# A change to a kernel

A Trainium2 kernel in Tile. Each change is traced through the code before it is run; then its result is given, and at the end why.

## The inputs

From the reference program:

~~~python
D_MODEL = 1024
BATCH = 1
SEQ = 128
DEPTH = 1
DEC_BATCH = 1
DEC_SEQ = 1024
PAST_LEN = 128
GRID_W = 64
POOL_GROUPS = 4
POOL_GROUP_WIDTH = 128
POOL_WIDTH = POOL_GROUPS * POOL_GROUP_WIDTH
POOL_WINDOWS = (2, 4, 8, 16)
LRU_WIDTH = D_MODEL
LRU_HEADS = 16
LRU_HEAD_DIM = LRU_WIDTH // LRU_HEADS
CONV_WIDTH = 4
CONV_LEFT = 2
LRU_C = 8.0
N_EXPERTS = 16
EXPERT_FF = 2048
CAPACITY_FACTOR = 2
N_MOD = 6
IN_WIDTH = POOL_WIDTH + LRU_WIDTH + 2 * D_MODEL
EPS = 1e-6
kernel_name = 'hybrid_pool_rglru_ecmoe_diffusion_step'
_drawn_inputs = setup_inputs
def setup_inputs(seed: int = 0) -> dict:
    key = jax.random.key(seed)
    ks = jax.random.split(key, 32)
    f32 = jnp.float32
    D, P, R, H, Dh, E, F = D_MODEL, POOL_WIDTH, LRU_WIDTH, LRU_HEADS, LRU_HEAD_DIM, N_EXPERTS, EXPERT_FF
    def nrm(k, shape, s):
        return jax.random.normal(k, shape, f32) * s
    a0 = jax.random.uniform(ks[19], (DEPTH, 2, R), f32, 0.9, 0.999)
    return {
        'x_prompt': nrm(ks[0], (BATCH, SEQ, D), 1.0),
        'x_sample': nrm(ks[1], (DEC_BATCH, DEC_SEQ, D), 1.0),
        'state_lru': nrm(ks[2], (DEC_BATCH, DEPTH, 2, R), 0.5),
        'c': nrm(ks[3], (DEC_BATCH, D), 1.0),
        'c_ctx': nrm(ks[4], (D,), 1.0),
        'norm1_g': 1.0 + nrm(ks[5], (DEPTH, D), 0.02),
        'norm2_g': 1.0 + nrm(ks[6], (DEPTH, D), 0.02),
        'final_g': 1.0 + nrm(ks[7], (D,), 0.02),
        'w_mod': nrm(ks[8], (DEPTH, D, N_MOD * D), 0.5 * D ** -0.5),
        'b_mod': nrm(ks[9], (DEPTH, N_MOD * D), 0.02),
        'w_in': nrm(ks[10], (DEPTH, D, IN_WIDTH), D ** -0.5),
        'pool_w': nrm(ks[11], (DEPTH, POOL_GROUPS, POOL_GROUP_WIDTH, POOL_GROUP_WIDTH), POOL_GROUP_WIDTH ** -0.5),
        'pool_scale': 1.0 + nrm(ks[12], (DEPTH, P), 0.02),
        'conv_w': nrm(ks[13], (DEPTH, CONV_WIDTH, R), CONV_WIDTH ** -0.5),
        'conv_b': nrm(ks[14], (DEPTH, R), 0.02),
        'lru_wr': nrm(ks[15], (DEPTH, 2, H, Dh, Dh), Dh ** -0.5),
        'lru_br': nrm(ks[16], (DEPTH, 2, R), 0.02),
        'lru_wi': nrm(ks[17], (DEPTH, 2, H, Dh, Dh), Dh ** -0.5),
        'lru_bi': nrm(ks[18], (DEPTH, 2, R), 0.02),
        'lru_lambda': jnp.log(a0) - jnp.log1p(-a0),
        'w_br_pool': nrm(ks[20], (DEPTH, P, D), P ** -0.5),
        'w_br_lru': nrm(ks[21], (DEPTH, R, D), R ** -0.5),
        'w_out': nrm(ks[22], (DEPTH, D, D), D ** -0.5),
        'router_w': nrm(ks[23], (DEPTH, D, E), D ** -0.5),
        'exp_w1': nrm(ks[24], (DEPTH, E, D, F), D ** -0.5),
        'exp_w3': nrm(ks[25], (DEPTH, E, D, F), D ** -0.5),
        'exp_w2': nrm(ks[26], (DEPTH, E, F, D), F ** -0.5),
    }
def setup_inputs(seed=0):
    import zlib
    import numpy as np
    out = dict(_drawn_inputs(seed))
    spreads = {}
    factors = {'state_lru': 6.698,
     'norm1_g': 3.91,
     'norm2_g': 8.0,
     'final_g': 7.812,
     'pool_scale': 8.0,
     'lru_br': 8.0,
     'lru_bi': 7.358,
     'conv_b': 3.486}
    for name, (base, spread) in spreads.items():
        noise = np.random.default_rng([zlib.crc32(name.encode()), seed]).standard_normal(out[name].shape)
        drawn = base * np.exp(spread * noise) if base else spread * noise
        out[name] = jnp.asarray(drawn.astype(out[name].dtype))
    for name, factor in factors.items():
        out[name] = (out[name] * factor).astype(out[name].dtype)
    return out
~~~

## The kernel

This version passes the check below. Parts that the changes do not touch are left out, as marked.

~~~python
from contextlib import ExitStack
import concourse.bass as bass
import concourse.tile as tile
from concourse import mybir
from concourse._compat import with_exitstack
from concourse.masks import make_identity
F32 = mybir.dt.float32
F32R = mybir.dt.float32r
BF16 = mybir.dt.bfloat16
I32 = mybir.dt.int32
U32 = mybir.dt.uint32
AF = mybir.ActivationFunctionType
OP = mybir.AluOpType
# ... lines 14 to 16 left out
P = 128
D = 1024
KD = D // P
SP = 128
SL = 1024
T = SP + SL
NT = T // P
CH = 384
NCH = T // CH
PW = 512
KP = PW // P
E = 16
FF = 2048
KF = FF // P
CAP = 128
PCAP = 16
S = CAP + PCAP
EPS = 1e-6
LW = 1161
LT = 1158
# ... lines 37 to 40 left out
def hybrid_step_kernel(ctx: ExitStack, tc: tile.TileContext, x_prompt, x_sample, state_lru, c, c_ctx,
# ... lines 42 to 45 left out
    V, A, G, PE, SY = nc.vector, nc.scalar, nc.gpsimd, nc.tensor, nc.sync
    def x_rows(i):
        return x_prompt[0] if i == 0 else x_sample[0, (i - 1) * P:i * P, :]
    const = ctx.enter_context(tc.tile_pool(name="const", bufs=1))
    dram = ctx.enter_context(tc.tile_pool(name="dram", bufs=1, space=DRAM))
    tpp = ctx.enter_context(tc.tile_pool(name="tpp", bufs=2, space=PSUM))
    ctx.enter_context(tc.manual_schedule())
    def tp_tile():
        return tpp.tile([P, 512], F32, name="tp")
    yh_d = dram.tile([KD, P, T], F32R, name="yh_d")
    yl_d = dram.tile([KD, P, T], F32R, name="yl_d")
    m_d = dram.tile([KD, P, T], F32, name="m_d")
    g2_d = dram.tile([KD, P, T], F32, name="g2_d")
    rows_d = dram.tile([8, D], F32, name="rows_d")
# ... lines 60 to 67 stand in the diff
    par_a = ini.tile([P, P], F32, name="par_a")
    par_b = ini.tile([P, P], F32, name="par_b")
    def flat(ap, n):
        return bass.AP(tensor=ap.tensor, offset=ap.offset, ap=[[P, n], [1, P]])
    IA, ofs = {}, 0
    for nm, ap, n in (("c", c, 8), ("ctx", c_ctx, 8), ("n1", norm1_g, 8), ("n2", norm2_g, 8),
                                     ("cw", conv_w, 32), ("cb", conv_b, 8), ("br", lru_br, 16),
                                     ("bi", lru_bi, 16), ("lam", lru_lambda, 16)):
        IA[nm] = ofs
        A.dma_start(par_a[ofs:ofs + n], flat(ap, n))
        ofs += n
    n_a = ofs
    IB, ofs = {}, 0
    for nm, ap, n in (("state", state_lru, 16), ("bm", b_mod, 48), ("ps", pool_scale, 4)):
        IB[nm] = ofs
        A.dma_start(par_b[ofs:ofs + n], flat(ap, n))
        ofs += n
    n_b = ofs
    ident = const.tile([P, P], F32, name="ident")
# ... lines 87 to 114 stand in the diff
    l_a = ini.tile([P, 16], F32, name="l_a")
    l_e = ini.tile([P, 16], F32, name="l_e")
    l_z = ini.tile([P, 16], F32, name="l_z")
    l_q = ini.tile([P, 16], F32, name="l_q")
    def softplus():
        A.activation(l_a, lamc, AF.Abs)
        A.activation(l_e, l_a, AF.Exp, scale=-1.0)
        V.tensor_scalar(l_z, l_e, 2.0, None, op0=OP.add)
        V.reciprocal(l_z, l_z)
        V.tensor_tensor(l_z, l_e, l_z, op=OP.mult)
        V.tensor_tensor(l_q, l_z, l_z, op=OP.mult)
# ... lines 126 to 129 left out
        V.tensor_tensor(l_a, l_a, l_z, op=OP.mult)
        V.tensor_scalar(l_e, lamc, -1.0, 0.0, op0=OP.mult, op1=OP.max)
        V.scalar_tensor_tensor(l_a, l_a, 2.0, l_e, op0=OP.mult, op1=OP.add)
        V.tensor_scalar(pk, l_a, 8.0, None, op0=OP.mult)
# ... lines 134 to 147 left out
    modc = const.tile([P, 3, 2, 16], F32, name="modc")
    s1 = const.tile([P, 2, KD], F32, name="s1")
    modcol = const.tile([P, 8, KD], F32, name="modcol")
    st_c = const.tile([P, 2, KD], F32, name="st_c")
    ss1 = const.tile([P, NT], F32, name="ss1")
    ss2 = const.tile([P, NT], F32, name="ss2")
    ss3 = const.tile([P, NT], F32, name="ss3")
    rs1, go1 = rms(ss1, "a", NT)
# ... lines 156 to 159 left out
    def acc_tile():
        return acc.tile([P, 3, 512], F32, name="a3")
    def split(raw):
        hi = wp.tile([P, 1024], F32R, name="hi")
        lo = wp.tile([P, 1024], F32R, name="lo")
        sh = list(raw.shape[1:])
        h, l = hi, lo
        if len(sh) == 2:
            h = hi[:, :sh[0] * sh[1]].rearrange("p (a b) -> p a b", a=sh[0])
            l = lo[:, :sh[0] * sh[1]].rearrange("p (a b) -> p a b", a=sh[0])
        A.copy(h, raw)
# ... lines 171 to 177 stand in the diff
        PE.matmul(out, wlo, xhi, start=False, stop=last)
    hn_hi = big.tile([P, KD, T], F32R, name="hn_hi", tag="H1")
    hn_lo = big.tile([P, KD, T], F32R, name="hn_lo", tag="H2")
    wm = w_mod[0]
    pmod = ExitStack()
    mrp = pmod.enter_context(tc.tile_pool(name="mrp", bufs=1, side="right"))
    def mod_cols(g, a0, na, mrow):
        t = tp_tile()
        for a in range(na):
            PE.transpose(t[:, 4 * a:4 * a + 4], mrow[:, a * P:(a + 1) * P], ident[:4, :4])
        tv = t[:, :4 * na].rearrange("p (a r) -> p a r", r=4)
        bm = col_b[:, IB["bm"] + g * 16 + a0:IB["bm"] + g * 16 + a0 + na]
        mtmp = mrp.tile([P, na, 2], F32, name="mtmp", bufs=2)
        V.tensor_tensor(mtmp, tv[:, :, 0:2], bm[:, :, None].to_broadcast([P, na, 2]), op=OP.add)
        V.tensor_tensor(modc[:, g, :, a0:a0 + na].rearrange("p z a -> p a z"), tv[:, :, 2:4], mtmp, op=OP.add)
# ... lines 193 to 239 stand in the diff
            dense_chunk(a3, w, kt, xh, xl, ch)
        return a3
    p0 = ExitStack()
    xsp = p0.enter_context(tc.tile_pool(name="xsp", bufs=1))
    xs = xsp.tile([P, NT, D], F32, name="xs")
    junk = xsp.tile([P, D], F32, name="junk")
    wraw = []
    def load_wm(q):
        r = xsp.tile([P, 1024], F32, name="wraw", bufs=7)
        SY.dma_start(r, wm[(q // 2) * P:(q // 2 + 1) * P, (q % 2) * 1024:(q % 2 + 1) * 1024])
        wraw.append(r)
    def load_x(i):
        SY.dma_start(xs[:, i, :], x_rows(i))
# ... lines 253 to 293 stand in the diff
        if n % 2:
            V.tensor_copy(mrow[:, n * 512:(n + 1) * 512], src)
        else:
            A.copy(mrow[:, n * 512:(n + 1) * 512], src)
    mod_cols(0, 0, 16, mrow)
# ... lines 299 to 319 stand in the diff
    spl.pop(("v", 0))
    spl.pop(("v", 1))
    softplus()
# ... lines 323 to 329 stand in the diff
    for a, b in ((0, 2), (LL, LL + 2), (1156, LW)):
        G.memset(vpad[:, a:b], 0.0)
    graw = lp.tile([P, 4, P], F32, name="graw")
    G.memset(graw, 0.0)
    LR = {}
# ... lines 335 to 341 stand in the diff
        A.copy(vpad[:, 132:132 + 256], a3[:, 0, SP:CH])
        A.copy(vpad[:, 388:388 + 768].rearrange("p (a b) -> p a b", a=2), a3[:, 1:3, :CH])
    def conv(j):
        vc = lp.tile([P, LT], F32, name="vc", bufs=2)
        V.tensor_scalar(vc, vpad[:, 2:2 + LT], ca("cw", 16 + j), ca("cb", j), op0=OP.mult, op1=OP.add)
        for k, o in ((0, 0), (1, 1), (3, 3)):
            V.scalar_tensor_tensor(vc, vpad[:, o:o + LT], ca("cw", 8 * k + j), vc, op0=OP.mult, op1=OP.add)
        vhi = lp.tile([P, LT], F32R, name="vhi")
        vlo = lp.tile([P, LT], F32R, name="vlo")
        V.tensor_copy(vhi, vc)
        G.tensor_tensor(vlo, vc, vhi.bitcast(F32), op=OP.subtract)
        ghi = lp.tile([P, 4, P], F32R, name="ghi")
        glo = lp.tile([P, 4, P], F32R, name="glo")
        V.tensor_copy(ghi, graw)
        V.tensor_tensor(glo, graw, ghi.bitcast(F32), op=OP.subtract)
        if j + 1 < KD:
            load_gates(j + 1)
        LR[j] = (vc, vhi, vlo, ghi, glo)
    def gates(j):
        vc, vhi, vlo, ghi, glo = LR[j]
        gt = []
        for m in range(4):
            a3 = acc_tile()
# ... lines 365 to 371 stand in the diff
        tt = []
        for z in range(2):
            t = lp.tile([P, LT], F32, name="lt", bufs=2)
            A.activation(t, gt[z], AF.Tanh, scale=pk[:, 8 * z + j:8 * z + j + 1])
# ... lines 376 to 389 stand in the diff
                o, aa, uu = (t[:, a:b] for t in (tt[z], gt[z], gt[2 + z]))
                if z:
                    o, aa, uu = o[:, ::-1], aa[:, ::-1], uu[:, ::-1]
                V.tensor_tensor_scan(o, aa, uu, init, op0=OP.mult, op1=OP.add)
# ... lines 394 to 400 stand in the diff
            V.tensor_copy(yh[:, o:o + n], tt[0][:, a:b])
            G.tensor_tensor(yl[:, o:o + n], tt[0][:, a:b], yh[:, o:o + n].bitcast(F32), op=OP.subtract)
        G.dma_start(yh_d[j], yh)
        G.dma_start(yl_d[j], yl)
    ppk = ExitStack()
    pdp = ExitStack()
    pyh = ExitStack()
    PADL = 16 * 80
# ... lines 409 to 419 stand in the diff
        pool_sb["icp"] = icp = pp.tile([P, 4, P], F32, name="icp")
        for g, w in enumerate(WINDOWS):
            for t, n in ((icl, GW), (icp, P)):
                G.memset(t[:, g, :], 1.0 / w)
                for q in range(w // 2):
                    G.memset(t[:, g, q:q + 1], 1.0 / (q + w // 2))
                for q in range(n - w // 2 + 1, n):
                    G.memset(t[:, g, q:q + 1], 1.0 / (n - q + w // 2))
        pwr = pp.tile([P, 4, P], F32, name="pwr", tag="ph")
        G.dma_start(pwr, pool_w[0].rearrange("g c d -> c g d"))
        pool_sb["pwh"] = pwh = pp.tile([P, 4, P], F32R, name="pwh")
        pool_sb["pwl"] = pwl = pp.tile([P, 4, P], F32R, name="pwl")
        V.tensor_copy(pwh, pwr)
        V.tensor_tensor(pwl, pwr, pwh.bitcast(F32), op=OP.subtract)
    def pool_evac(g, a3):
        pp, ppad = pool_sb["pool"], pool_sb["pad"]
# ... lines 436 to 442 left out
        bufs = [pp.tile([P, PADT], F32, name=f"pw{i}") for i in range(2)]
# ... lines 444 to 453 left out
        V.tensor_tensor(pll, cl, icb, op=OP.mult)
        V.tensor_tensor(pll, pll, lat, op=OP.subtract)
# ... lines 456 to 458 left out
        plo = pp.tile([P, T], F32R, name="plo")
        V.tensor_copy(ph, pl)
        V.tensor_tensor(plo, pl, ph.bitcast(F32), op=OP.subtract)
        pool_sb[g] = (pl, ph, plo)
    def pool_mm(g):
        pl, ph, plo = pool_sb[g]
        a3 = acc_tile()
        for ch in range(NCH):
            cs = slice(ch * CH, (ch + 1) * CH)
            mm3(a3[:, ch, :CH], pool_sb["pwh"][:, g, :], pool_sb["pwl"][:, g, :], ph[:, cs], plo[:, cs], True, True)
# ... lines 469 to 485 stand in the diff
            V.scalar_tensor_tensor(modcol[:, 2 + z, :], modc[:, 2, z, :8], 1.0, col_a[:, IA["n2"]:IA["n2"] + KD],
                                   op0=OP.add, op1=OP.mult)
            V.tensor_copy(modcol[:, 4 + z, :], modc[:, 1, z, 8:])
            V.tensor_copy(modcol[:, 6 + z, :], modc[:, 2, z, 8:])
        t = tp_tile()
        PE.transpose(t[:64, :P], modcol.rearrange("p a b -> p (a b)"), ident)
        mr = mrp.tile([64, P], F32, name="mr", bufs=1)
        A.copy(mr, t[:64, :P])
        SY.dma_start(rows_d.rearrange("r (j q) -> (r j) q", q=P), mr)
    def gate_evac(a3):
        g = sgp.tile([P, T], F32, name="sg")
        A.activation(g.rearrange("p (a b) -> p a b", a=3), a3[:, :, :CH], AF.Sigmoid)
# ... lines 498 to 508 stand in the diff
            v_evac(va[1])
# ... lines 510 to 522 stand in the diff
                cs = slice(ch * CH, (ch + 1) * CH)
                G.dma_start(y_lo[:, :, cs], yl_d[:, :, cs].rearrange("k p t -> p k t"))
# ... lines 525 to 533 stand in the diff
            a3 = dense(w, KP, pool_sb["yh"], pool_sb["yl"])
        elif kind == "bl":
            a3 = acc_tile()
            hi, lo = w
            for ch in range(NCH):
                cs = slice(ch * CH, (ch + 1) * CH)
                for k in range(KD):
                    PE.matmul(a3[:, ch, :CH], hi[:, k, :], y_hi[:, k, cs], start=k == 0, stop=False)
                    PE.matmul(a3[:, ch, :CH], lo[:, k, :], y_hi[:, k, cs], start=False, stop=False)
            for ch in range(NCH):
                cs = slice(ch * CH, (ch + 1) * CH)
                for k in range(KD):
                    PE.matmul(a3[:, ch, :CH], hi[:, k, :], y_lo[:, k, cs], start=False, stop=k == KD - 1)
        else:
            a3 = dense(w, KD, hn_hi, hn_lo)
        for f in late:
            f()
        late = []
# ... lines 552 to 565 stand in the diff
                y_hi = yhp.tile([P, KD, T], F32R, name="y_hi")
                for k in range(KD):
                    G.dma_start(y_hi[:, k, :], yh_d[k])
        elif kind == "g2":
            A.dma_start(g2_d[j], gate_evac(a3))
            gates(j)
        elif kind == "bp":
            gv = g1s[j].rearrange("p (a b) -> p a b", a=3)
            V.tensor_tensor(gv, gv, a3[:, :, :CH], op=OP.mult)
            G.dma_start(m_d[j], g1s.pop(j))
# ... lines 576 to 592 left out
    wop = pyh.enter_context(tc.tile_pool(name="wop", bufs=1, reuse_waits="tile"))
# ... lines 594 to 601 left out
    for k in range(KD):
        for h in range(2):
            hs = slice(h * 512, (h + 1) * 512)
            A.copy(wo_hi[:, k, hs], wos[k][:, hs])
            (G if k % 4 == 3 else V).tensor_tensor(wo_lo[:, k, hs], wos[k][:, hs], wo_hi[:, k, hs].bitcast(F32),
                                                   op=OP.subtract)
        if k + 4 < KD:
            wos.append(raw_tile())
            SY.dma_start(wos[k + 4], w_out[0, (k + 4) * P:(k + 5) * P, :])
    pmod.close()
    wstk.close()
# ... lines 613 to 619 stand in the diff
        return bass.AP(tensor=rows_d.tensor, offset=rows_d.offset + r * D, ap=[[0, P], [1, D]])
    rw = tk.tile([P, KD, E], F32, name="rw", bufs=1)
    SY.dma_start(rw, router_w[0].rearrange("(k p) e -> p k e", p=P))
    g1r = [tk.tile([P, D], F32, name=f"g1r{z}", bufs=1) for z in range(2)]
    mrows = {}
    def load_mrows(z):
        mrows[z] = (tk.tile([P, D], F32, name="s2r", bufs=1), tk.tile([P, D], F32, name="t2r", bufs=1))
        SY.dma_start(mrows[z][0], row(2 + z))
        SY.dma_start(mrows[z][1], row(4 + z))
    for z in range(2):
# ... lines 630 to 632 left out
    def project(i, h):
        z = 1 if i else 0
        hs = slice(h * 512, (h + 1) * 512)
# ... lines 636 to 646 left out
        PE.matmul(out, xhi, whi, start=first, stop=False)
        PE.matmul(out, xlo, whi, start=False, stop=False)
        PE.matmul(out, xhi, wlo, start=False, stop=last)
    hns = {}
    def norm2(i):
        z = 1 if i else 0
        x2 = x2s[i]
        hn = tk.tile([P, D], F32, name="hn", bufs=2)
        A.activation(hn, x2, AF.Square, accum_out=ss2[:, i:i + 1])
        go2(slice(i, i + 1))
        V.scalar_tensor_tensor(hn, x2, rs2[:, i:i + 1], mrows[z][0], op0=OP.mult, op1=OP.mult)
        V.tensor_tensor(hn, hn, mrows[z][1], op=OP.add)
# ... lines 659 to 686 left out
    for i, h in steps:
        project(i, h)
        if h == 1:
            if done:
                router(done.pop())
            norm2(i)
            done.append(i)
    router(done.pop())
    ptk.close()
    pw.close()
    pyh.close()
    pdp.close()
# ... lines 699 to 705 stand in the diff
    V.tensor_reduce(mx, lg, axis=AX.X, op=OP.add)
    V.reciprocal(mx, mx)
    V.tensor_tensor(lg, lg, mx[:, :, None].to_broadcast([P, NT, E]), op=OP.mult)
    for g in range(3):
        t = tp_tile()
# ... lines 711 to 722 stand in the diff
            V.max(val[:, s], a)
# ... lines 724 to 735 stand in the diff
        es = slice(8 * g, 8 * g + 8)
        A.dma_start(pgv[:, g:g + 1], pval[es])
        A.dma_start(pgf[:, g:g + 1], pixf[es])
    choose(aff[:, SP:], lval, lidx, CAP)
    V.tensor_copy(lixf, lidx)
    t = tp_tile()
    PE.transpose(t[:, :E], lval, ident[:E, :E])
    PE.transpose(t[:, E:2 * E], lixf, ident[:E, :E])
    V.tensor_copy(lgi, t[:, E:2 * E])
# ... lines 745 to 756 stand in the diff
            for w in (exp_w1, exp_w3):
                for kh in range(2):
                    chunks.append(w[0, e, kh * 512:(kh + 1) * 512, fb * 512:(fb + 1) * 512])
        for db in range(2):
# ... lines 761 to 767 stand in the diff
            r = ep.tile([P, 4, 512], F32, name="raw", bufs=RB)
            SY.dma_start(r, chunks[n].rearrange("(k p) f -> p k f", p=P))
            raw[n] = r
    def split_chunk(n):
        if n >= NC:
            return
        r = raw.pop(n)
        hi = ep.tile([P, 4, 512], F32R, name="hi", bufs=HB)
        lo = ep.tile([P, 4, 512], BF16, name="lo", bufs=HB)
        A.copy(hi, r)
# ... lines 778 to 781 left out
    def x_fetch(src, idx, tag="xg"):
        xg = ep.tile([P, D], F32, name="xg", tag=tag, bufs=2 if tag == "rows" else 1)
        G.indirect_dma_start(out=xg, out_offset=None, in_=src,
                             in_offset=bass.IndirectOffsetOnAxis(ap=idx, axis=0))
        return xg
    def to_cols(xg, dst):
        for h in range(2):
            t = tp_tile()
            for k in range(4):
                PE.transpose(t[:, k * P:(k + 1) * P], xg[:, (4 * h + k) * P:(4 * h + k + 1) * P], ident)
            A.copy(dst[:, 4 * h:4 * h + 4, :], t.rearrange("p (a b) -> p a b", a=4))
    xps = {}
# ... lines 794 to 808 stand in the diff
        return x2, xb
    iot = ep.tile([P, P], F32, name="iot")
    G.iota(iot, pattern=[[1, P]], base=0, channel_multiplier=0, allow_small_or_imprecise_dtypes=True)
    yps = {}
    def products(wt, x2, xb, j, a, q, k0, first, last):
        o = a[:, q, :2 * S]
        js = slice(j * P, (j + 1) * P)
        nw = 4 * len(wt)
        for k in range(nw):
            PE.matmul(o, wt[k // 4][0][:, k % 4, js], x2[:, k0 + k, :], start=first and k == 0, stop=False)
# ... lines 819 to 821 left out
    def sums(a, dst):
        b = ep.tile([P, 2, S], F32, name="bs", bufs=3)
        A.copy(b, a[:, :, S:2 * S])
        V.tensor_tensor(dst, a[:, :, :S], b, op=OP.add)
    def acc_pair():
        return acc3.tile([P, 2, 512], F32, name="ac")
    def finish(e, ot):
        rows = ep.tile([P, D], F32, name="rows", bufs=2)
        for h in range(2):
# ... lines 831 to 837 stand in the diff
        if e % 8 == 7:
            g = e // 8
# ... lines 840 to 852 stand in the diff
    for n in range(RB):
        load_chunk(n)
    nxt = [0]
    def ahead(n):
# ... lines 857 to 863 stand in the diff
    prev = None
    for e in range(E):
        x2, xb = X.pop(e)
        hh = ep.tile([P, KF, 2 * S], F32R, name="hh")
        hb = ep.tile([P, KF, S], BF16, name="hb")
        if e + 1 < E:
            fetched = x_fetch(hn_d[:, :], lgn[:, e + 1:e + 2])
        for fb in range(4):
            hs = []
            for w in range(2):
# ... lines 874 to 882 left out
                base += 2
                if w == 0:
                    A.activation(h, h, AF.Silu)
                if prev is not None and fb == 0 and w == 0:
                    finish(*prev)
                    prev = None
            h1, h3 = hs
            fs = slice(4 * fb, 4 * fb + 4)
            V.tensor_tensor(h1, h1, h3, op=OP.mult)
# ... lines 892 to 899 stand in the diff
        for db in range(2):
            aa = [acc_pair() for _ in range(2)]
            for half in range(2):
                wt = [hl[base], hl[base + 1]]
                for q in range(4):
                    products(wt, hh, hb, q, aa[q // 2], q % 2, 8 * half, half == 0, half == 1)
                    if q % 2 == 1:
                        ahead(base + 5 + q // 2)
                        if half == 1:
# ... lines 909 to 914 stand in the diff
    finish(*prev)
    fg = ep.tile([P, D], F32, name="fg", tag="xg", bufs=1)
    A.dma_start(fg, bass.AP(tensor=final_g.tensor, offset=final_g.offset, ap=[[0, P], [1, D]]))
    for i in range(NT):
        if i == 0:
            x3 = x2p
        else:
            x3 = ep.tile([P, 4, 512], F32, name="raw", bufs=RB).rearrange("p a b -> p (a b)")[:, :D]
            SY.dma_start(x3, x3_d[(i - 1) * P:i * P, :])
        o = ep.tile([P, D], F32, name="rows", bufs=2)
        A.activation(o, x3, AF.Square, accum_out=ss3[:, i:i + 1])
# ... lines 926 to 933 left out
def kernel(**inputs):
# ... lines 935 to 941 left out
    for name in _INS:
        a = _np.ascontiguousarray(inputs[name])
        arrays[f"in_{name}_dram"] = a
        args.append(nc.dram_tensor(f"in_{name}_dram", a.shape, _mybir.dt.from_np(a.dtype), kind="ExternalInput").ap())
    for i, (shape, dtype) in enumerate(_OUTS):
        dt = _mybir.dt.from_np(_np.dtype(dtype))
        args.append(nc.dram_tensor(f"out_{i}_dram", shape, dt, kind="ExternalOutput").ap())
# ... lines 949 to 952 left out
~~~

## The check

Each version is built for the chip and then run in the instruction-level simulator with its race detector on. The run must end, and the outputs must be finite and agree with the reference within bounds. A version can fail by a data race, a semaphore race, a deadlock, NaN or inf, wrong values, a read of memory that it has not written, or a refusal by the build. The simulator fills memory that was never written with NaN and refuses most reads of bytes that still belong to an earlier tile. Tile gives a tile its slot at its first write; tiles of one tag take their slots in the order in which the code first writes them, while other ready work may be reordered; a deadlock over slots is found when the kernel is built.

## Change 1, to the kernel above

~~~diff
--- before.py
+++ after.py
@@ -60,8 +60,9 @@
     hn_d = dram.tile([T, D], F32, name="hn_d")
     x3_d = dram.tile([SL, D], F32, name="x3_d")
     wstk = ExitStack()
-    wp = wstk.enter_context(tc.tile_pool(name="wp", bufs=3, side="right"))
+    wp = wstk.enter_context(tc.tile_pool(name="wp", bufs=4, side="right"))
     p1 = ExitStack()
+    cnp = p1.enter_context(tc.tile_pool(name="cnp", bufs=1))
     big = p1.enter_context(tc.tile_pool(name="big", bufs=1))
     pst = ExitStack()
     ini = pst.enter_context(tc.tile_pool(name="ini", bufs=1))
@@ -87,28 +88,10 @@
     make_identity(nc, ident)
     col_a = const.tile([P, P], F32, name="col_a")
     col_b = const.tile([P, P], F32, name="col_b")
-    tpa = tp_tile()
-    PE.transpose(tpa[:, :n_a], par_a[:n_a], ident[:n_a, :n_a])
-    A.copy(col_a[:, :n_a], tpa[:, :n_a])
-    tpb = tp_tile()
-    PE.transpose(tpb[:, :n_b], par_b[:n_b], ident[:n_b, :n_b])
-    V.tensor_copy(col_b[:, :n_b], tpb[:, :n_b])
     def ca(nm, j):
         return col_a[:, IA[nm] + j:IA[nm] + j + 1]
     def cb(nm, j):
         return col_b[:, IB[nm] + j:IB[nm] + j + 1]
-    sil = const.tile([P, 2, KD], F32, name="sil")
-    A.activation(sil[:, 0, :], col_a[:, IA["ctx"]:IA["ctx"] + KD], AF.Silu)
-    A.activation(sil[:, 1, :], col_a[:, IA["c"]:IA["c"] + KD], AF.Silu)
-    zer = ini.tile([P, P], F32, name="zer")
-    G.memset(zer, 0.0)
-    cond = const.tile([P, KD, P], F32R, name="cond")
-    for k in range(KD):
-        V.tensor_copy(cond[:, k, :], zer)
-    for z in range(2):
-        V.tensor_copy(cond[:, :, z], sil[:, z, :])
-    for z in range(2):
-        V.tensor_tensor(cond[:, :, 2 + z], sil[:, z, :], cond[:, :, z].bitcast(F32), op=OP.subtract)
     lamc = col_a[:, IA["lam"]:IA["lam"] + 16]
     nk = const.tile([P, 16], F32, name="nk")
     pk = const.tile([P, 16], F32, name="pk")
@@ -171,7 +154,7 @@
         V.tensor_tensor(l, raw, h.bitcast(F32), op=OP.subtract)
         return h, l
     def raw_tile():
-        return wp.tile([P, 1024], F32, name="raw", bufs=4)
+        return wp.tile([P, 1024], F32, name="raw", bufs=3)
     def mm3(out, whi, wlo, xhi, xlo, first, last):
         PE.matmul(out, whi, xhi, start=first, stop=False)
         PE.matmul(out, whi, xlo, start=False, stop=False)
@@ -193,47 +176,49 @@
     seq = []
     for j in range(8):
         seq += [("v", j), ("g2", j)]
-    seq += [("g1", 0)] + [("p", j) for j in range(4)] + [("g1", 1), ("bp", 0), ("bp", 1)]
+    seq += [("g1", 0), ("p", 0), ("p", 1), ("p", 2), ("p", 3), ("g1", 1), ("bp", 0), ("bp", 1)]
     for j in range(2, 8):
         seq += [("g1", j), ("bp", j)]
-    seq += [("bl", j) for j in range(8)]
-    full = []
-    n = 0
-    for jb in seq:
-        if jb[0] != "v" and jb[0] != "g2" and n < 16:
+    full = [("v", 0), ("v", 1), ("g2", 0), ("g2", 1)]
+    for n, jb in enumerate(seq[4:]):
+        full.append(jb)
+        if n < 32:
             full.append(("m", n))
-            n += 1
-        full.append(jb)
-    seq = [("v", 0), ("v", 1), ("g2", 0), ("g2", 1)] + full[4:]
+    seq = full + [("bl", j) for j in range(8)]
     first = {"v": 512, "p": 0, "g1": 1536, "g2": 2560, "bp": 0, "bl": 0}
     need = []
     for i, (kind, j) in enumerate(seq):
         if kind == "m":
-            for h in range(2):
-                need.append((i, wm[h * 512:(h + 1) * 512, 2048 + j * 256:2048 + (j + 1) * 256], 4, 256, h))
+            q, h = divmod(j, 2)
+            need.append((i, wm[h * 512:(h + 1) * 512, 2048 + q * 256:2048 + (q + 1) * 256], 4, 256))
         else:
             w = w_br_pool[0] if kind == "bp" else w_br_lru[0] if kind == "bl" else w_in[0]
             c0 = first[kind] + j * P
-            need.append((i, w[:, c0:c0 + P], KP if kind == "bp" else KD, P, 0))
+            need.append((i, w[:, c0:c0 + P], KP if kind == "bp" else KD, P))
     raws, spl = {}, {}
     issued = [0]
     def issue(n):
         while issued[0] < min(n, len(need)):
-            i, w, kt, nc_, h = need[issued[0]]
+            i, w, kt, nc_ = need[issued[0]]
             v = raw_tile()[:, :kt * nc_].rearrange("p (k f) -> p k f", k=kt)
             SY.dma_start(v, w.rearrange("(k p) f -> p k f", p=P))
-            raws[i, h] = v
+            raws[i] = v
             issued[0] += 1
-    def do_split(i):
-        if seq[i][0] == "m":
-            spl[seq[i]] = [split(raws.pop((i, h))) for h in range(2)]
-        else:
-            spl[seq[i]] = split(raws.pop((i, 0)))
-    def dense_chunk(a3, w, kt, xh, xl, ch):
+    done_split = [0]
+    def do_split(n):
+        while done_split[0] < min(n, len(seq)):
+            i = done_split[0]
+            issue(i + 1)
+            spl[seq[i]] = split(raws.pop(i))
+            done_split[0] += 1
+            issue(i + 3)
+    def dense_chunk(a3, w, kt, xh, xl, ch, hook=None):
         hi, lo = w
         cs = slice(ch * CH, (ch + 1) * CH)
         for k in range(kt):
             mm3(a3[:, ch, :CH], hi[:, k, :], lo[:, k, :], xh[:, k, cs], xl[:, k, cs], k == 0, k == kt - 1)
+            if hook is not None:
+                hook(k)
     def dense(w, kt, xh, xl):
         a3 = acc_tile()
         for ch in range(NCH):
@@ -253,41 +238,70 @@
     for q in range(7):
         load_wm(q)
     mp = [acc_tile(), acc_tile()]
+    wsp = [split(wraw[q]) for q in range(2)]
+    tpa = tp_tile()
+    PE.transpose(tpa[:, :n_a], par_a[:n_a], ident[:n_a, :n_a])
+    A.copy(col_a[:, :n_a], tpa[:, :n_a])
+    tpb = tp_tile()
+    PE.transpose(tpb[:, :n_b], par_b[:n_b], ident[:n_b, :n_b])
+    V.tensor_copy(col_b[:, :n_b], tpb[:, :n_b])
+    sil = cnp.tile([P, 2, KD], F32, name="sil")
+    A.activation(sil[:, 0, :], col_a[:, IA["ctx"]:IA["ctx"] + KD], AF.Silu)
+    A.activation(sil[:, 1, :], col_a[:, IA["c"]:IA["c"] + KD], AF.Silu)
+    zer = ini.tile([P, P], F32, name="zer")
+    G.memset(zer, 0.0)
+    cond = cnp.tile([P, KD, P], F32R, name="cond")
+    for k in range(KD):
+        V.tensor_copy(cond[:, k, :], zer)
+    for z in range(2):
+        V.tensor_copy(cond[:, :, z], sil[:, z, :])
+    for z in range(2):
+        V.tensor_tensor(cond[:, :, 2 + z], sil[:, z, :], cond[:, :, z].bitcast(F32), op=OP.subtract)
+    def sq1(g):
+        for i in range(3 * g, 3 * g + 3):
+            A.activation(junk, xs[:, i, :], AF.Square, accum_out=ss1[:, i:i + 1])
+    def norm1(g):
+        go1(slice(3 * g, 3 * g + 3))
+        for i in range(3 * g, 3 * g + 3):
+            V.tensor_scalar(xs[:, i, :], xs[:, i, :], rs1[:, i:i + 1], None, op0=OP.mult)
     for q in range(2 * KD):
         k, h = divmod(q, 2)
-        hi, lo = split(wraw[q])
+        hi, lo = wsp[q] if q < 2 else split(wraw[q])
         if q + 7 < 2 * KD:
             load_wm(q + 7)
+        if q == 1:
+            for i in range(3):
+                load_x(i)
+        if q == 10:
+            sq1(0)
+        if q == 13:
+            norm1(0)
         for n in range(2):
             ch = 2 * h + n
             o = mp[ch // 3][:, ch % 3, :]
             PE.matmul(o, cond[:, k, :], hi[:, n * 512:(n + 1) * 512], start=k == 0, stop=False)
             PE.matmul(o, cond[:, k, :], lo[:, n * 512:(n + 1) * 512], start=False, stop=k == KD - 1)
         if q == 9:
-            for i in range(3):
-                load_x(i)
             issue(2)
             for i in range(3, NT):
                 load_x(i)
-    def norm1(g):
-        gs = slice(3 * g, 3 * g + 3)
-        for i in range(3 * g, 3 * g + 3):
-            A.activation(junk, xs[:, i, :], AF.Square, accum_out=ss1[:, i:i + 1])
-        go1(gs)
-        for i in range(3 * g, 3 * g + 3):
-            V.tensor_scalar(xs[:, i, :], xs[:, i, :], rs1[:, i:i + 1], None, op0=OP.mult)
-    def hn_chunk(ch):
+    def hn_cols(ch, k):
         cs = slice(ch * CH, (ch + 1) * CH)
-        for k in range(KD):
-            t = tp_tile()
-            for q in range(3):
-                PE.transpose(t[:, q * P:(q + 1) * P], xs[:, 3 * ch + q, k * P:(k + 1) * P], ident)
-            f = xsp.tile([P, CH], F32, name="hf", bufs=3)
-            for a, b, z in ([(0, SP, 0), (SP, CH, 1)] if ch == 0 else [(0, CH, 1)]):
-                sc, bi = s1[:, z, k:k + 1], modc[:, 0, z, k:k + 1]
-                A.activation(hn_hi[:, k, ch * CH + a:ch * CH + b], t[:, a:b], AF.Identity, bias=bi, scale=sc)
+        t = tp_tile()
+        for q in range(3):
+            PE.transpose(t[:, q * P:(q + 1) * P], xs[:, 3 * ch + q, k * P:(k + 1) * P], ident)
+        f = xsp.tile([P, CH], F32, name="hf", bufs=2)
+        for a, b, z in ([(0, SP, 0), (SP, CH, 1)] if ch == 0 else [(0, CH, 1)]):
+            sc, bi = s1[:, z, k:k + 1], modc[:, 0, z, k:k + 1]
+            if k % 3:
+                A.activation(f[:, a:b], t[:, a:b], AF.Identity, bias=bi, scale=sc)
+            else:
                 V.tensor_scalar(f[:, a:b], t[:, a:b], sc, bi, op0=OP.mult, op1=OP.add)
-            (G if k % 3 == 2 else V).tensor_tensor(hn_lo[:, k, cs], f, hn_hi[:, k, cs].bitcast(F32), op=OP.subtract)
+        if k % 3:
+            V.tensor_copy(hn_hi[:, k, cs], f)
+        else:
+            A.copy(hn_hi[:, k, cs], f)
+        (G if k % 3 == 2 else V).tensor_tensor(hn_lo[:, k, cs], f, hn_hi[:, k, cs].bitcast(F32), op=OP.subtract)
     mrow = xsp.tile([4, 2048], F32, name="mrow")
     for n in range(4):
         src = mp[n // 3][:4, n % 3, :]
@@ -299,21 +313,26 @@
     for z in range(2):
         V.scalar_tensor_tensor(s1[:, z, :], modc[:, 0, z, 8:], 1.0, col_a[:, IA["n1"]:IA["n1"] + KD],
                                op0=OP.add, op1=OP.mult)
-    norm1(0)
-    do_split(0)
-    do_split(1)
-    hn_chunk(0)
-    norm1(1)
+    do_split(2)
+    for k in range(KD):
+        hn_cols(0, k)
+        if k == 2:
+            sq1(1)
+        if k == 5:
+            norm1(1)
     va = [acc_tile(), acc_tile()]
-    def dense_v(j, ch):
-        dense_chunk(va[j], spl["v", j], KD, hn_hi, hn_lo, ch)
-    dense_v(0, 0)
-    hn_chunk(1)
-    norm1(2)
+    def dense_v(j, ch, hook=None):
+        dense_chunk(va[j], spl["v", j], KD, hn_hi, hn_lo, ch, hook)
+    def hook1(k):
+        hn_cols(1, k)
+        if k == 2:
+            sq1(2)
+        if k == 5:
+            norm1(2)
+    dense_v(0, 0, hook1)
     dense_v(1, 0)
-    dense_v(0, 1)
-    hn_chunk(2)
-    issue(5)
+    dense_v(0, 1, lambda k: hn_cols(2, k))
+    do_split(4)
     dense_v(1, 1)
     dense_v(0, 2)
     dense_v(1, 2)
@@ -323,7 +342,7 @@
     p0.close()
     pst.close()
     psg = ExitStack()
-    sgp = psg.enter_context(tc.tile_pool(name="sgp", bufs=3))
+    sgp = psg.enter_context(tc.tile_pool(name="sgp", bufs=2))
     lw = ExitStack()
     lp = lw.enter_context(tc.tile_pool(name="lp", bufs=1))
     vpad = lp.tile([P, LW], F32, name="vpad")
@@ -335,7 +354,7 @@
     def load_gates(j):
         for m, w in enumerate((lru_wr, lru_wi)):
             for h in range(2):
-                G.dma_start(graw[h * 64:(h + 1) * 64, 2 * m:2 * m + 2, h * 64:(h + 1) * 64],
+                SY.dma_start(graw[h * 64:(h + 1) * 64, 2 * m:2 * m + 2, h * 64:(h + 1) * 64],
                              w[0, :, 2 * j + h].rearrange("z d e -> d z e"))
     def v_evac(a3):
         A.copy(vpad[:, 2:2 + SP], a3[:, 0, :SP])
@@ -365,7 +384,7 @@
             for ch in range(3):
                 cs = slice(ch * 386, (ch + 1) * 386)
                 mm3(a3[:, ch, :386], ghi[:, m, :], glo[:, m, :], vhi[:, cs], vlo[:, cs], True, True)
-            r = lp.tile([P, LT], F32, name="gate", bufs=4)
+            r = lp.tile([P, LT], F32, name="gate", bufs=5)
             A.activation(r.rearrange("p (a b) -> p a b", a=3), a3[:, :, :386], AF.Sigmoid,
                          bias=ca("br" if m < 2 else "bi", 8 * (m % 2) + j))
             gt.append(r)
@@ -376,14 +395,17 @@
             tt.append(t)
         for z in range(2):
             A.activation(gt[z], gt[z], AF.Exp, scale=nk[:, 8 * z + j:8 * z + j + 1])
+            q = lp.tile([P, LT], F32, name="lq", bufs=1)
+            A.activation(q, gt[z], AF.Square)
+            V.scalar_tensor_tensor(tt[z], q, 1.0, tt[z], op0=OP.add, op1=OP.mult)
+        for z in range(2):
             G.tensor_tensor(gt[2 + z], gt[2 + z], vc, op=OP.mult)
-        for z in range(2):
-            q = lp.tile([P, LT], F32, name="lq", bufs=1)
-            G.tensor_tensor(q, gt[z], gt[z], op=OP.mult)
-            V.scalar_tensor_tensor(tt[z], q, 1.0, tt[z], op0=OP.add, op1=OP.mult)
         for z in range(2):
             A.activation(tt[z], tt[z], AF.Sqrt)
             V.tensor_tensor(gt[2 + z], gt[2 + z], tt[z], op=OP.mult)
+        LR[j] = (gt, tt)
+    def scans(j):
+        gt, tt = LR.pop(j)
         for z in range(2):
             for n, (a, b) in enumerate(((0, SP), (LL, LL + SL))):
                 init = 0.0 if n == 0 else cb("state", 8 * z + j)
@@ -394,7 +416,7 @@
         V.tensor_copy(st_c[:, 0, j:j + 1], tt[0][:, SP - 1:SP])
         V.tensor_copy(st_c[:, 1, j:j + 1], tt[1][:, 0:1])
         yh = lp.tile([P, T], F32R, name="yh", tag="lq", bufs=1)
-        yl = lp.tile([P, T], F32R, name="yl", tag="gate", bufs=4)
+        yl = lp.tile([P, T], F32R, name="yl", tag="gate", bufs=5)
         for a, b, o in ((0, SP, 0), (LL, LL + SL, SP)):
             n = b - a
             V.tensor_tensor(tt[0][:, a:b], tt[0][:, a:b], tt[1][:, a:b], op=OP.add)
@@ -409,11 +431,11 @@
     PADT = PADL + 144
     pool_sb = {}
     def pool_setup():
-        dp = pdp.enter_context(tc.tile_pool(name="dp", bufs=1))
+        dp = pdp.enter_context(tc.tile_pool(name="dp", bufs=1, reuse_waits="tile"))
         pool_sb["dp"] = dp
         yp = dp.tile([P, 2, KP, T], F32R, name="yp", tag="D")
         pool_sb["yh"], pool_sb["yl"] = yp[:, 0], yp[:, 1]
-        pp = pool_sb["pool"] = ppk.enter_context(tc.tile_pool(name="pp", bufs=1))
+        pp = pool_sb["pool"] = ppk.enter_context(tc.tile_pool(name="pp", bufs=1, reuse_waits="tile"))
         pool_sb["pad"] = ppad = pp.tile([P, PADT], F32, name="ppad")
         G.memset(ppad, 0.0)
         pool_sb["icl"] = icl = pp.tile([P, 4, GW], F32, name="icl")
@@ -469,17 +491,18 @@
         A.activation(pl.rearrange("p (a b) -> p a b", a=3), a3[:, :, :CH], AF.Copy, scale=cb("ps", g))
         V.tensor_copy(pool_sb["yh"][:, g, :], pl)
         G.tensor_tensor(pool_sb["yl"][:, g, :], pl, pool_sb["yh"][:, g, :].bitcast(F32), op=OP.subtract)
-    def mod_block(q, w):
-        t = tp_tile()
-        for h in range(2):
-            hi, lo = w[h]
-            for k in range(4):
-                kk = 4 * h + k
-                PE.matmul(t[:, :256], cond[:, kk, :], hi[:, k, :], start=kk == 0, stop=False)
-                PE.matmul(t[:, :256], cond[:, kk, :], lo[:, k, :], start=False, stop=kk == KD - 1)
-        mrow = mrp.tile([4, 256], F32, name="mrow", bufs=2)
-        A.copy(mrow, t[:4, :256])
-        return lambda: mod_cols(1 + q // 8, 2 * (q % 8), 2, mrow)
+    mod_ps = {}
+    def mod_block(q, h, w):
+        t = mod_ps.setdefault(q, tp_tile() if h == 0 else None)
+        hi, lo = w
+        for k in range(4):
+            kk = 4 * h + k
+            PE.matmul(t[:, :256], cond[:, kk, :], hi[:, k, :], start=kk == 0, stop=False)
+            PE.matmul(t[:, :256], cond[:, kk, :], lo[:, k, :], start=False, stop=kk == KD - 1)
+        if h:
+            mrow = mrp.tile([4, 256], F32, name="mrow", bufs=2)
+            A.copy(mrow, t[:4, :256])
+            later.append([5, lambda: mod_cols(1 + q // 8, 2 * (q % 8), 2, mrow)])
     def mod_rows():
         for z in range(2):
             V.tensor_copy(modcol[:, z, :], modc[:, 1, z, :8])
@@ -498,11 +521,14 @@
         return g
     g1s = {}
     late = []
+    later = []
     load_gates(0)
     v_evac(va[0])
     for j in range(2):
-        do_split(2 + j)
+        do_split(5 + j)
         conv(j)
+        if j:
+            scans(0)
         a3 = dense(spl.pop(("g2", j)), KD, hn_hi, hn_lo)
         A.dma_start(g2_d[j], gate_evac(a3))
         if j == 0:
@@ -510,13 +536,12 @@
         gates(j)
     for i in range(4, len(seq)):
         kind, j = seq[i]
-        issue(sum(1 for q in need if q[0] <= i))
-        if i == 4:
-            do_split(i)
-        if i + 1 < len(seq):
-            issue(sum(1 for q in need if q[0] <= i + 1))
-            do_split(i + 1)
-        issue(sum(1 for q in need if q[0] <= i + 1) + 3)
+        do_split(i + 4)
+        for d in list(later):
+            d[0] -= 1
+            if d[0] <= 0:
+                d[1]()
+                later.remove(d)
         if kind == "bl" and j == 0:
             y_lo = big.tile([P, KD, T], F32R, name="y_lo", tag="H1")
             for ch in range(NCH):
@@ -525,9 +550,9 @@
             mg_hi = pool_sb["dp"].tile([P, KD, T], F32R, name="mg_hi", tag="D")
             mg_lo = big.tile([P, KD, T], F32R, name="mg_lo", tag="H2")
         if kind == "m":
-            late.append(mod_block(j, spl.pop((kind, j))))
-            if j == 15:
-                late.append(mod_rows)
+            mod_block(j // 2, j % 2, spl.pop((kind, j)))
+            if j == 31:
+                later.append([6, mod_rows])
             continue
         w = spl.pop((kind, j))
         if kind == "bp":
@@ -552,14 +577,16 @@
         if kind == "v":
             v_evac(a3)
             conv(j)
+            scans(j - 1)
         elif kind == "p":
-            if j == 0:
-                lw.close()
-                pool_setup()
             pool_evac(j, a3)
             late.append(lambda j=j: pool_mm(j))
         elif kind == "g1":
             g1s[j] = gate_evac(a3)
+            if j == 0:
+                scans(KD - 1)
+                lw.close()
+                pool_setup()
             if j == 3:
                 ppk.close()
                 yhp = pyh.enter_context(tc.tile_pool(name="yhp", bufs=1, reuse_waits="tile"))
@@ -613,7 +640,6 @@
     route = ctx.enter_context(tc.tile_pool(name="route", bufs=1, side="right"))
     x2p = route.tile([P, D], F32, name="x2p")
     lg = route.tile([P, NT, E], F32, name="lg")
-    aff = route.tile([E, T], F32, name="aff")
     ptk = ExitStack()
     tk = ptk.enter_context(tc.tile_pool(name="tk", bufs=2, side="right", reuse_waits="tile"))
     def row(r):
@@ -699,7 +725,16 @@
     psg.close()
     p1.close()
     sm = ctx.enter_context(tc.tile_pool(name="sm", bufs=1, side="right"))
-    mx = sm.tile([P, NT], F32, name="mx")
+    pgv = sm.tile([P, 2], F32, name="pgv")
+    pgf = sm.tile([P, 2], F32, name="pgf")
+    pgi = sm.tile([P, 2], I32, name="pgi")
+    lgv = sm.tile([P, E], F32, name="lgv")
+    lgi = sm.tile([P, E], I32, name="lgi")
+    lgn = sm.tile([P, E], I32, name="lgn")
+    pch = ExitStack()
+    chp = pch.enter_context(tc.tile_pool(name="chp", bufs=1, side="right"))
+    aff = chp.tile([E, T], F32, name="aff")
+    mx = chp.tile([P, NT], F32, name="mx")
     V.tensor_reduce(mx, lg, axis=AX.X, op=OP.max)
     V.tensor_tensor(lg, lg, mx[:, :, None].to_broadcast([P, NT, E]), op=OP.subtract)
     A.activation(lg, lg, AF.Exp)
@@ -711,12 +746,12 @@
         for q in range(3):
             PE.transpose(t[:E, q * P:(q + 1) * P], lg[:, 3 * g + q, :], ident)
         A.copy(aff[:, g * CH:(g + 1) * CH], t[:E, :CH])
-    pval = sm.tile([E, PCAP], F32, name="pval")
-    pidx = sm.tile([E, PCAP], U32, name="pidx")
-    pixf = sm.tile([E, PCAP], F32, name="pixf")
-    lval = sm.tile([E, CAP], F32, name="lval")
-    lidx = sm.tile([E, CAP], U32, name="lidx")
-    lixf = sm.tile([E, CAP], F32, name="lixf")
+    pval = chp.tile([E, PCAP], F32, name="pval")
+    pidx = chp.tile([E, PCAP], U32, name="pidx")
+    pixf = chp.tile([E, PCAP], F32, name="pixf")
+    lval = chp.tile([E, CAP], F32, name="lval")
+    lidx = chp.tile([E, CAP], U32, name="lidx")
+    lixf = chp.tile([E, CAP], F32, name="lixf")
     def choose(a, val, idx, n):
         for r in range(n // 8):
             s = slice(8 * r, 8 * r + 8)
@@ -724,12 +759,6 @@
             V.max_index(idx[:, s], val[:, s], a)
             if r + 1 < n // 8:
                 V.match_replace(a, val[:, s], a, -1.0)
-    pgv = sm.tile([P, 2], F32, name="pgv")
-    pgf = sm.tile([P, 2], F32, name="pgf")
-    pgi = sm.tile([P, 2], I32, name="pgi")
-    lgv = sm.tile([P, E], F32, name="lgv")
-    lgi = sm.tile([P, E], I32, name="lgi")
-    lgn = sm.tile([P, E], I32, name="lgn")
     choose(aff[:, :SP], pval, pidx, PCAP)
     V.tensor_copy(pixf, pidx)
     for g in range(2):
@@ -745,12 +774,12 @@
     V.tensor_scalar(lgn, t[:, E:2 * E], float(SP), None, op0=OP.add)
     V.tensor_copy(lgv, t[:, :E])
     V.tensor_copy(pgi, pgf)
+    pch.close()
     pe = ExitStack()
     ep = pe.enter_context(tc.tile_pool(name="ep", bufs=1, reuse_waits="tile"))
     acc3 = pe.enter_context(tc.tile_pool(name="acc3", bufs=3, space=PSUM))
-    g2r = [ep.tile([P, D], F32, name=f"g2r{z}") for z in range(2)]
-    for z in range(2):
-        A.dma_start(g2r[z], row(6 + z))
+    g2r = ep.tile([P, D], F32, name="g2r")
+    A.dma_start(g2r, row(7))
     chunks = []
     for e in range(E):
         for fb in range(4):
@@ -761,7 +790,7 @@
             for q in range(4):
                 chunks.append(exp_w2[0, e, q * 512:(q + 1) * 512, db * 512:(db + 1) * 512])
     NC = len(chunks)
-    RB, HB = 3, 6
+    RB, HB = 5, 6
     raw, hl = {}, {}
     def load_chunk(n):
         if n < NC:
@@ -794,15 +823,17 @@
     def x_cols(e, xg):
         if e % 8 == 0:
             pg = x_fetch(hn_d[:, :], pgi[:, e // 8:e // 8 + 1], "rows")
-            xp = ep.tile([P, KD, P], F32, name="xp")
+            xp = ep.tile([P, KD, P], F32, name="xp", tag="xp")
             to_cols(pg, xp)
             xps[e // 8] = xp
         xf = ep.tile([P, KD, S], F32, name="xf")
-        to_cols(xg, xf[:, :, :CAP])
         q = (e % 8) * PCAP
         G.tensor_copy(xf[:, :, CAP:], xps[e // 8][:, :, q:q + PCAP])
-        x2 = ep.tile([P, KD, 2 * S], F32R, name="x2", bufs=2)
-        xb = ep.tile([P, KD, S], BF16, name="xb", bufs=2)
+        to_cols(xg, xf[:, :, :CAP])
+        return xf
+    def x_parts(xf):
+        x2 = ep.tile([P, KD, 2 * S], F32R, name="x2")
+        xb = ep.tile([P, KD, S], BF16, name="xb")
         A.copy(x2[:, :, :S], xf)
         G.tensor_tensor(x2[:, :, S:], xf, x2[:, :, :S].bitcast(F32), op=OP.subtract)
         A.copy(xb, xf)
@@ -831,7 +862,7 @@
             t = tp_tile()
             for k in range(4):
                 PE.transpose(t[:, k * P:(k + 1) * P], ot[:, 4 * h + k, :CAP], ident)
-            V.scalar_tensor_tensor(rows[:, h * 512:(h + 1) * 512], t, lgv[:, e:e + 1], g2r[1][:, h * 512:(h + 1) * 512],
+            V.scalar_tensor_tensor(rows[:, h * 512:(h + 1) * 512], t, lgv[:, e:e + 1], g2r[:, h * 512:(h + 1) * 512],
                                    op0=OP.mult, op1=OP.mult)
         G.indirect_dma_start(out=x3_d[:, :], out_offset=bass.IndirectOffsetOnAxis(ap=lgi[:, e:e + 1], axis=0),
                              in_=rows, in_offset=None, compute_op=OP.add)
@@ -840,13 +871,15 @@
             oh = ep.tile([P, P], F32, name="oh")
             V.tensor_scalar(oh, iot, pgf[:, g:g + 1], None, op0=OP.is_equal)
             pr = ep.tile([P, D], F32, name="rows", bufs=2)
+            gc = ep.tile([P, KD, S], F32, name="gc", tag="xf").rearrange("p a b -> p (a b)")[:, :D]
+            A.dma_start(gc, row(6))
             yp = yps[g]
             for h in range(2):
                 hs = slice(h * 512, (h + 1) * 512)
                 t = tp_tile()
                 for k in range(4):
                     PE.transpose(t[:, k * P:(k + 1) * P], yp[:, 4 * h + k, :], ident)
-                V.scalar_tensor_tensor(pr[:, hs], t, pgv[:, g:g + 1], g2r[0][:, hs], op0=OP.mult, op1=OP.mult)
+                V.scalar_tensor_tensor(pr[:, hs], t, pgv[:, g:g + 1], gc[:, hs], op0=OP.mult, op1=OP.mult)
                 t = tp_tile()
                 PE.matmul(t, oh, pr[:, hs], start=True, stop=True)
                 V.tensor_tensor(x2p[:, hs], x2p[:, hs], t, op=OP.add)
@@ -857,7 +890,7 @@
         while nxt[0] < min(n, NC):
             split_chunk(nxt[0])
             nxt[0] += 1
-    X = {0: x_cols(0, x_fetch(hn_d[:, :], lgn[:, 0:1]))}
+    X = {0: x_parts(x_cols(0, x_fetch(hn_d[:, :], lgn[:, 0:1])))}
     fetched = {}
     ahead(4)
     base = 0
@@ -892,8 +925,6 @@
             A.copy(hh[:, fs, :S], h1)
             V.tensor_tensor(hh[:, fs, S:], h1, hh[:, fs, :S].bitcast(F32), op=OP.subtract)
             G.tensor_copy(hb[:, fs], h1)
-            if fb == 2 and e + 1 < E:
-                X[e + 1] = x_cols(e + 1, fetched)
         ot = ep.tile([P, KD, S], F32, name="ot")
         if e % 8 == 0:
             yps[e // 8] = ep.tile([P, KD, P], F32, name="yps")
@@ -909,6 +940,11 @@
                             d = 4 * db + q - 1
                             sums(aa[q // 2], ot[:, d:d + 2])
                 base += 2
+                if db == 0 and e + 1 < E:
+                    if half == 0:
+                        xf = x_cols(e + 1, fetched)
+                    else:
+                        X[e + 1] = x_parts(xf)
         q = (e % 8) * PCAP
         G.tensor_copy(yps[e // 8][:, :, q:q + PCAP], ot[:, :, CAP:])
         prev = (e, ot)
~~~

### Trace

1. Hunks in order, no judgement.
- `wp` goes from 3 to 4 bufs (tags hi, lo). New pool `cnp` sits in `p1`.
- The `tpa`/`tpb` transposes, `sil`, `zer` and `cond` move down. `sil` and `cond` go to `cnp`.
- Tag `raw` in `wp` goes from 4 to 3.
- `seq` is rebuilt with 32 half `m` jobs. `need` gets one entry per job. `do_split(n)` becomes a counter, and `dense_chunk` gains a hook.
- Prologue: early splits of wraw 0 and 1, `sq1`/`norm1` split apart, `hn_cols` per k, `hf` 3 to 2.
- `sgp` 3 to 2. `load_gates` moves to SY. `gate` 4 to 5. `scans(j)` leaves `gates(j)`.
- `dp` and `pp` get `reuse_waits="tile"`. `mod_block` spans two jobs through `mod_ps`. `later` carries countdowns. `pool_setup` moves to g1 0.
- `aff` and the selection tiles go to `chp`. `g2r` keeps row 7 only, and row 6 is loaded into `gc` (tag xf).
- `RB` 3 to 5, `x2`/`xb` to one buffer, `x_cols` split into `x_cols` and `x_parts` and moved into the w2 loop.

2. Moved `col_a`. Who reads it before the copy? `lamc`, `ca` and `cb` are views or closures. `softplus()` runs after the dense_v block, and `s1` and `mod_cols(0, ...)` come after `A.copy(col_a...)`. `cond` is complete before `PE.matmul(o, cond[:, k, :], ...)`. Its last reader is m 31, at index 67, before `p1.close()`. Lines 134 to 147 are left out, so a reader there cannot be excluded. No printed line reads early.

3. Space in the p0 phase, bytes per partition.
- wp: 4·4096·2 + 3·4096 = 45056. H1 and H2: 73728.
- xsp: 36864 + 4096 + 28672 + 3072 + 8192 = 80896.
- cnp: 4160. Visible const: about 2624. ini: 1792. mrp: 256 + 2048 + 512 = 2816.
- The sum is 211072 against about 208 KiB. The unseen `rms` tiles are [P, NT]-sized, 64 each if padded, and would take some hundreds.

The growth over the old code is 4096 − 1536 = 2560. It fits on the visible figures, with under 2 KiB spare.

4. Space later.
- lp: 4672 + 2048 + 9280 + 9280 + 4096 + 23200 + 9280 + 4640 = 66496. With wp, big, sgp 9216, cnp and the rest it is about 205000, below the limit.
- ep: raw adds 16384. x2 gives back 9216, xb 2304, g2r 4096, chp about 6300, and cnp is gone. The net falls.

5. Does the new `seq` hold? `seq[4:]` has 32 entries, so n runs 0..31 and all 32 m jobs appear. m n sits at index 5+2n, and bl at 68..75. `q, h = divmod(j, 2)` picks rows h·512 and columns 2048+256q, shape [4, 256], matching `hi[:, k, :]` for four k.

6. Slots for hi and lo. After `do_split(2)` and `do_split(4)`, v0, v1, g2 0 and g2 1 hold four. `do_split(5)` needs v0's slot, and its reads end at `dense_v(0, 2)`, which is earlier. `do_split(6)` takes v1's. At i=4, `do_split(8)` splits 6 and 7 into the slots of both g2 jobs, already popped. At i=40, entries 40..43 are held. At i=75, min() stops the counter. Four suffice.

7. Slots of `raw`. Splitting i and then `issue(i + 3)` leaves i+1 and i+2 outstanding, within three. What of w_out? The loop `if k + 4 < KD: wos.append(raw_tile())` shows four tiles loaded before k=0, by lines left out. The fourth DMA now waits for wos[0], whose readers `A.copy(wo_hi...)` and the subtraction stand later in the code. Those readers run on ACT and VectorE and need only wos[0], loaded earlier. The slot is given at first write and other ready work may go ahead, so SY waits for ACT and V while neither waits for load 3. For k=0..3 the loads 4..7 each need wos[1..4] read, which again depend only on earlier loads. There is no cycle, unless `manual_schedule` insists on one strict global order, which the page does not show.

8. Hooks. `dense_v(0, 0, hook1)` opens accumulation in va[0] bank 0 while `hn_cols(1, k)` transposes into tp banks. The Trainium skill's PSUM page says a first matmul clears bits only in its own bank and quadrants, so the open sum survives. hn writes columns 384..767 while the dense reads 0..383. `norm1(1)` is issued before hook1, and `norm1(2)` at k=5, before the `hn_cols(2, k)` hook. Group 0: x loaded at q=1, squares at q=10, scaling at q=13. `f` is fully written for ch 0 by its two segments, then copied to `hn_hi`, then subtracted.

9. A tp bank held between m(2q) and m(2q+1), with only two banks: could `mod_cols` or another user be stuck? m(2q+1) is at 7+4q and its callback fires at 12+4q. The next odd half ends at 11+4q and the next even half starts at 13+4q. Thus it fires with no mod bank held. For q=15 that is index 72, and `mod_rows` (count 6 from 67) fires at 73, below 76. `mod_ps.setdefault` with h=1 returns the existing tile. The `mrow` tiles of q and q+1 are both live at 11+4q, two buffers. `start=kk == 0` occurs once, and h=1 continues in the same bank.

10. scans. Calls: 0 in the j=1 trip, 1..6 at v2..v7, 7 at g1 0 before `lw.close()`. Each precedes `gates(j+1)`, so tt's two buffers and the gate tag work: four gates, the fifth for yl, then the first gate reused after scans has read it. `LR[j]` is replaced by (gt, tt) after its five-tuple was unpacked. `q` (lq) written by ACT is read by V, and yh takes that slot later. The coefficient math is unchanged.

11. sg with two buffers: g1 0 and g1 1 are both held until bp 0 and bp 1, then one pair at a time. g2 gates are released by their DMA. The bl evacuation (lines 576 to 592) is left out; whether it needs three sg tiles at once is not shown.

12. `load_gates` on SY: plain copies with no cast, legal on HWDGE. The wait on ghi/glo's reads of graw depends only on earlier work. `pp` and `dp` over lp: `G.memset(ppad, 0.0)` follows `scans(KD - 1)`, whose yh/yl DMAs are accessors of lp tiles, so the tile-level waits of a `pp` or `dp` tile on their bytes name them.

13. Experts. x2(e) is last read in the fb loop, and `x_parts(xf)` runs at db 0, half 1, after it. xf(e+1) is consumed there, before `gc` takes the tag in `finish` during e=8, fb 0, and after the loop for e=15. xp(8) is written at e=7, after xp(0)'s last use at e=6. `row(6)` and `row(7)` match `modcol[:, 6 + z]`. `pgi`, `lgn`, `lgv` and `pgf` live in `sm`, and `pch.close()` follows every read of `chp`. The start call `x_parts(x_cols(0, ...))` is consistent.

14. Weighing. No printed line gives a certain fault. The riskiest change is three raw slots against four w_out loads, closed by `A.copy(wo_hi[:, k, hs], wos[k][:, hs])` needing only the earlier load. Behind it come the thin p0 space and the unseen sg users. The forecast is that the version passes, with a build-time slot deadlock as the main alternative.

Verdict before the run: it passes the check (chance of passing: 75 in 100).

### Result

The version passed the check.

## Why change 1 passed

A near version deadlocked:

~~~text
DeadlockException: Deadlock detected!
Tile gc_15565 (needed by I-15566, InstDMACopy from kernel.py::875) is waiting for a slot of tag 'xp' of pool 'ep' (bufs=1); all of that tag's slots are held by xp_15171.
Tile raw_15627 (needed by I-15628, InstDMACopy from kernel.py::798) is waiting for a slot of tag 'raw' (without tag= or offset=, a tile's tag is its name) of pool 'ep' (bufs=5); all of that tag's slots are held by raw_15365, raw_15404, raw_15446, raw_15500, raw_15543.
If the tiles on a line above must be live at the same time, raise bufs= for their tag or give some of them another tag.
  line 985, in kernel: with _tile.TileContext(nc) as tc:
~~~

From that version to this one:

~~~diff
--- before.py
+++ after.py
@@ -177,5 +177,5 @@
     for j in range(8):
         seq += [("v", j), ("g2", j)]
-    seq += [("g1", 0), ("p", 0), ("g1", 1), ("p", 1), ("p", 2), ("p", 3), ("bp", 0), ("bp", 1)]
+    seq += [("g1", 0), ("p", 0), ("p", 1), ("p", 2), ("p", 3), ("g1", 1), ("bp", 0), ("bp", 1)]
     for j in range(2, 8):
         seq += [("g1", j), ("bp", j)]
@@ -872,5 +872,5 @@
             V.tensor_scalar(oh, iot, pgf[:, g:g + 1], None, op0=OP.is_equal)
             pr = ep.tile([P, D], F32, name="rows", bufs=2)
-            gc = ep.tile([P, D], F32, name="gc", tag="xp")
+            gc = ep.tile([P, KD, S], F32, name="gc", tag="xf").rearrange("p a b -> p (a b)")[:, :D]
             A.dma_start(gc, row(6))
             yp = yps[g]
~~~

The place most easily broken is the slot that `gc` borrows in `finish`. `finish(*prev)` for e=7 runs in trip e=8, at fb 0, w 0. In this version `gc` carries `tag="xf"`. xf for e=8 was filled and consumed in trip e=7 (`xf = x_cols(e + 1, fetched)`, then `X[e + 1] = x_parts(xf)`), and xf for e=9 is first written only at db 0 of trip e=8. All readers of the old holder therefore precede `gc`, and `gc` is read in the same `finish`. The view `[:, :D]` takes 1024 of 8·144 = 1152 elements.

The near version used `tag="xp"`. There the one slot is held by the group-1 xp, written by `x_cols(8, ...)` in trip e=7 and still to be read by `G.tensor_copy(xf[:, :, CAP:], xps[e // 8][:, :, q:q + PCAP])` for e=9 to 15. The message names this: gc_15565 waits on `xp`, held by xp_15171. Likely `A.dma_start(gc, row(6))` then holds back ACT, whose `A.copy(hi, r)` would free the five `raw` tiles; the message lists those as full but does not print that link.

The deciding rule, from the message and the code: where a tag has one buffer, a tile takes the slot only when all the holder's accesses, reads and writes, can finish without it.

On a chip. No chip run of this version is shown, and a pass in the simulator leaves that open.

The trace in hindsight. The forecast was right. Step 13 decided it: it placed the use of xf(e+1) at db 0, half 1, before `gc` takes the tag in trip e=8, and ran the e=15 case too. Its recounted figures, such as 211072 bytes, indices 5+2n and callbacks at 12+4q, agree with the code. Step 14 named the three `raw` slots for w_out as the riskiest access rather than `gc`.

Step 7 rested on left-out lines for the four early w_out loads, step 3 on unseen `rms` tiles, and step 11 on an unseen bl evacuation. The pass settles that the build finds room and no slot deadlock in these.

To carry over. When a temporary borrows the tag of another tile in a one-buffer pool, list every later reader of the tile that holds the slot at that moment in code order, including readers in later loop trips, and check that the borrowed size covers the view.
